# Two transformer layers with three attention branches and a pooled mixing branch

A Trainium2 kernel in raw Bass, and a series of changes to it. Each change is traced through the code, then its result is given.

The kernel runs two layers over 272 tokens, streaming projection weights through `raw` and splitting weights and activations into high and low parts that feed three matmuls per product. `make_plan` gives every stage a position, for most of them slot plus a per-engine offset, and each engine walks its own stages in sorted order. The tensor engine forms projections, sums of squares, scores and transposes in PSUM; the scalar engine squares, lifts and exponentiates; the vector engine adds, rescales and rotates. Shared buffers such as `sq`, `qw`, `rn`, `norm_ps`, `swap_ps` and `pooled` pass from stage to stage under counting semaphores such as `summed`, `stat_done`, `fin_done` and `mixed_ps`. Since every engine is in order, a wait is satisfiable only if its producer does not stand behind something that waits for it.

## The inputs

The reference program's inputs, by name, type and shape:

~~~text
x: float32 [1, 256, 2048]
meta_tokens: float32 [16, 2048]
norm_w: float32 [2, 2048]
w_in: float32 [2, 2048, 5824]
w_out: float32 [2, 2048, 2048]
a_q_norm: float32 [2, 64]
a_k_norm: float32 [2, 64]
a_lambda: float32 [2, 4, 64]
a_subln: float32 [2, 128]
b_q_norm: float32 [2, 128]
b_k_norm: float32 [2, 128]
c_q_lat_norm: float32 [2, 384]
c_kv_lat_norm: float32 [2, 256]
c_w_uq: float32 [2, 384, 768]
c_w_ukv: float32 [2, 256, 1024]
c_q_norm: float32 [2, 192]
c_k_norm: float32 [2, 192]
d_w_group: float32 [2, 4, 128, 128]
d_scale: float32 [2, 512]
~~~

## The kernel

This version passes the check below. Parts that the changes do not touch are left out, as marked.

~~~python
import math
from contextlib import ExitStack
import numpy as np
from concourse import mybir
D_MODEL, SEQ, DEPTH, N_META, GRID_W = 2048, 256, 2, 16, 64
L = N_META + SEQ
EPS = 1e-6
KT = D_MODEL // 128
CK = 4
CHUNK = CK * 256
N_PAIRS = 23
O_PAIRS = D_MODEL // 256
U_CHUNKS = 5
LEAD_PAIRS = 4
SLOTS = 4 * N_PAIRS + U_CHUNKS + 4 * O_PAIRS
ENTRIES = (SLOTS + 1) // 2
RAW, RING, AHEAD = 3, 4, 3
WARM = 5
K_BLOCKS = [(0, 128), (128, 128), (256, L - 256)]
OFF = dict(aq=0, ak=512, av=1024, ag=1536, bq=2048, bk=2560, bv=2816, bg=3072, cq=3584, ckv=3968,
           ckr=4224, cg=4288, du=4800, dg=5312)
PAIRS = [("cq", 0), ("ckv", 0), ("cqr", 2), ("cg", 0), ("cg", 2), ("du", 0), ("du", 2),
         ("aq", 0), ("ak", 0), ("av", 0), ("ag", 0), ("aq", 2), ("ak", 2), ("av", 2), ("ag", 2),
         ("bk", 0), ("bv", 0), ("bq", 0), ("bg", 0), ("bq", 2), ("bg", 2), ("dg", 0), ("dg", 2)]
PC = dict(norm=0, aq=16, ak=17, sub=18, bq=19, bk=21, cq=23, ckv=26, qn=28, qr=30, kn=31, kr=33, dsc=34)
N_PAR = 38
B_HEAD_AT = (0, 2, 1, 3)
PAIRED = ("bq", "bk", "qn", "kn")
N_MATS = 4 * 128
CC = dict(ident=0, ones=128, halves=256, swap32=384, edge=N_MATS,
          **{name: N_MATS + 64 + L * i
             for i, name in enumerate(("cos_a", "sin_a", "neg_b", "cos_b", "sin_b", "cos_c", "sin_c"))})
N_CONST = N_MATS + 64 + 7 * L
def lambda_init(layer):
    return 0.8 - 0.6 * math.exp(-0.3 * layer)
def pair_slot(p):
    return 4 * p + (U_CHUNKS if p >= LEAD_PAIRS else 0)
def pair_end(layer, p):
    return 6 + p if layer == 0 and p < 2 else pair_slot(p) + 3
def out_end(n):
    return pair_slot(N_PAIRS) + (6 + n if n < 2 else 4 * n + 3)
def first_query(layer):
    return N_META if layer == DEPTH - 1 else 0
def query_tiles(layer):
    q0 = first_query(layer)
    return [(q, min(128, L - q)) for q in range(q0, L, 128)]
def summed_with(layer, i):
    tiles = query_tiles(layer)
    if tiles[-1][1] < 128 and i >= len(tiles) - 2:
        return len(tiles) - 2, len(tiles) - 1
    return i, i
OUT_ORDER = (0, 2, 1, 3)
FIRST_STEP = {("c", 0): (5, 3), ("c", 2): (7, 1), ("a", 0): (10, 2), ("a", 1): (12, 1), ("a", 2): (14, 1),
              ("a", 3): (16, 1), ("b", 0): (19, -1), ("b", 2): (21, 0)}
GATE_LATER = {("cg", 0): 5, ("cg", 1): 4, ("cg", 2): 0, ("cg", 3): 2, ("ag", 0): 0, ("ag", 1): 2, ("ag", 2): 2,
              ("ag", 3): 1, ("bg", 0): 0, ("bg", 1): 2, ("bg", 2): 0, ("bg", 3): 1, ("dg", 0): 0, ("dg", 1): 2,
              ("dg", 2): 0, ("dg", 3): 1}
def score_steps(layer):
    n = len(query_tiles(layer))
    first = {key: pair_slot(p) + more for key, (p, more) in FIRST_STEP.items()}
    return [(s0 + 2 * i, b, h, i) for (b, h), s0 in first.items() for i in range(n)]
AT_TENSOR = dict(chunk=0.5, score=0.515, lat_stat=0.595, xsum=0.6, rope_stat=0.6, sub_stat=0.6, mix=0.605, pv=0.61,
                 p_turn=0.863, v_turn=1.817)
AT_SCALAR = dict(rope_fin=-0.166, lat_fin=0.07, mix_out=0.09, lat_pre=0.097, sub_fin=0.1, rope_pre=0.11,
                 y_split=0.205, xscale=0.283, sub_pre=0.439, x_out=0.55, p_out=0.56, gate=0.574, s_exp=0.579,
                 lift=0.6, up_out=0.705, split=0.71, x_square=0.72, y_gate=0.23, lam_exp=0.793, v_out=1.297)
AT_VECTOR = dict(sq_sum=0.2, rope_mid=0.25, s_max=-0.418, lam_dot=-0.35, sub_fin=-0.345, rope_fin=-0.34, lat_fin=0.055, head_out=0.17,
                 y_split=0.19, pool=0.266, xscale=0.283, gate=0.336, s_scale=0.491, x_out=0.512, rescale=0.55,
                 x_add=0.614, split=0.71, lam_out=0.82, y_gate=0.284)
MOVED = {("split", 1, 56): 0.54, ("lift", 1, 2, 1): 0.49, ("lift", 0, 22, 0): -0.39, ("split", 1, 102): 0.87,
         ("rescale", 0, 20, 1): 1.01, ("split", 1, 101): 0.95}
def make_plan(at_engine):
    plan = []
    def at(slot, stage):
        kind = "y_gate" if stage[:2] == ("y_split", "gate") else stage[0]
        if kind in at_engine:
            plan.append((slot + at_engine[kind] + MOVED.get(stage, 0), len(plan), stage))
    for n in (0, 1):
        plan += [(-11, 2 * n, ("split_half", n)), (-11, 2 * n + 1, ("x_half", n))]
    for s in range(1, AHEAD + 1):
        plan.append((-10 + 2 * s, 0, ("split", 0, s)))
    plan += [(-5, 0, ("x_first", 0, 1)), (-3, 0, ("x_first", 0, 2)), (2.9, 0, ("x_first", 0, 3))]
    for g in range(DEPTH * SLOTS):
        at(g, ("chunk", *divmod(g, SLOTS)))
        if AHEAD < g + AHEAD < DEPTH * SLOTS:
            at(g, ("split", *divmod(g + AHEAD, SLOTS)))
    for l in range(DEPTH):
        g0 = l * SLOTS
        if l == 0:
            for c in range(4):
                at(c + 5, ("x_square", l, c))
            for n in range(3):
                at(n + 7, ("x_add", l, n))
            for n, stage in enumerate(("lam_dot", "lam_exp", "lam_out")):
                at(13 + n, (stage, l))
        at(g0 + (2 if l else 10), ("xsum", l))
        at(g0 + (3 if l else 11), ("xscale", l))
        for p, (kind, i0) in enumerate(PAIRS):
            end = g0 + pair_end(l, p)
            for j in (0, 1):
                at(end, ("lift", l, p, j))
                at(end if l else max(11, end), ("rescale", l, p, j))
                s = end + 1 + j
                if kind in ("aq", "ak"):
                    at(s, ("rope_pre", l, kind, i0 + j, j))
                    at(s, ("rope_stat", l, kind, i0 + j))
                    at(s + 1, ("rope_fin", l, kind, i0 + j))
                elif kind in ("bq", "bk"):
                    if j == 0:
                        at(s, ("rope_pre", l, kind, i0 // 2, None))
                        at(s, ("sq_sum", "rope", l, kind, i0 // 2))
                        at(s, ("rope_mid", l, kind, i0 // 2))
                        at(s + 1, ("rope_stat", l, kind, i0 // 2))
                        at(s + 2, ("rope_fin", l, kind, i0 // 2))
                elif kind in ("av", "bv"):
                    at(s, ("v_turn", l, kind, i0 + j, j))
                    at(s + 1, ("v_out", l, kind, i0 + j))
                elif kind in ("ag", "bg", "cg", "dg"):
                    s = end + 1 + GATE_LATER[(kind, i0 + j)]
                    at(s, ("gate", l, kind, i0 + j, j))
                    if kind == "dg":
                        at(s + 1, ("y_split", "gate", l, kind, i0 + j, j))
                elif kind == "du":
                    at(s, ("pool", l, i0 + j, j))
                    at(s + 1, ("mix", l, i0 + j))
                    at(s + 2, ("mix_out", l, i0 + j))
        s = g0 + pair_slot(3)
        for n, key in enumerate(("cq", "ckv")):
            at(s + n, ("lat_pre", l, key))
            at(s + n, ("sq_sum", "lat", l, key))
            at(s + n + 1, ("lat_stat", l, key))
            at(s + n + 2, ("lat_fin", l, key))
            at(s + 2 + 2 * n, ("y_split", "lat_fin", l, key))
        at(s + 4, ("rope_pre", l, "kr", 0, None))
        at(s + 5, ("rope_stat", l, "kr", 0))
        at(s + 6, ("rope_fin", l, "kr", 0))
        for c in range(U_CHUNKS):
            at(s + 4 + c, ("up_out", l, c))
        posts = [("qn", 0), ("kn", 0), ("qr", 0), ("qn", 1), ("kn", 1), ("qr", 1)]
        for n, (key, i) in enumerate(posts):
            s = g0 + pair_slot(4) + 1 + n
            at(s, ("rope_pre", l, key, i, None))
            if key in PAIRED:
                at(s, ("sq_sum", "rope", l, key, i))
            at(s + 1, ("rope_stat", l, key, i))
            at(s + 2, ("rope_fin", l, key, i))
        last = len(query_tiles(l)) - 1
        for n, (s, b, h, i) in enumerate(score_steps(l)):
            s += g0
            at(s, ("score", l, n))
            at(s + 1, ("s_max", l, n))
            at(s + 1, ("s_exp", l, n))
            at(s + 1, ("s_scale", l, n))
            at(s + 2, ("p_turn", l, n))
            at(s + 3, ("p_out", l, n))
            if i < summed_with(l, i)[1]:
                continue
            at(s + 3, ("pv", l, n))
            if b != "a":
                at(s + 4, ("head_out", l, n))
                at(s + 4, ("y_split", "head_out", l, n))
            elif i == last:
                s = sub_slot(l, n, s + 4)
                at(s, ("sub_pre", l, n))
                at(s, ("sub_stat", l, n))
                at(s + 1, ("sub_fin", l, n))
                at(s + 1, ("y_split", "sub_fin", l, n))
        for n in range(O_PAIRS):
            at(g0 + out_end(n), ("x_out", l, n))
    return [("setup", 0)] + [stage for _, _, stage in sorted(plan)]
def sub_slot(l, n, s):
    taken = set()
    for p, (kind, _) in enumerate(PAIRS):
        if kind in ("aq", "ak", "bq", "bk"):
            taken |= {pair_slot(p) + 4, pair_slot(p) + 5}
    while s - l * SLOTS in taken:
        s += 1
    return s
def build(nc, xt, w_stream, params, lam_rows, consts, out):
    F32, F32R = mybir.dt.float32, mybir.dt.float32r
    ALU, ACT, AX = mybir.AluOpType, mybir.ActivationFunctionType, mybir.AxisListType
    ctx = ExitStack()
    def sb(name, shape, dt=F32):
        return ctx.enter_context(nc.sbuf_tensor(name, shape, dt))
    def bank(name):
        return ctx.enter_context(nc.psum_tensor(name, [128, 512], F32))
    def sem(name):
        return ctx.enter_context(nc.semaphore(name))
# ... lines 189 to 201 left out
    g_st = sb("g_st", [128, 4, L])
    c_st = sb("c_st", [128, 8, L])
    row = sb("row", [128, 2, L + 16])
    sq = sb("sq", [128, 4, L])
# ... lines 206 to 227 left out
    def const(name, n=L):
        return con[:, CC[name]:CC[name] + n]
    ident, ones, halves = const("ident", 128), const("ones", 128), const("halves", 128)
    swap = {"c": const("swap32", 128)}
    def pcol(l, name, i=0):
        c = l * N_PAR + PC[name] + i
        return par[:, c:c + 1]
    LATENT = {"cq": (0, 3), "ckv": (3, 2)}
    SCALE = {"a": 64 ** -0.5, "b": 128 ** -0.5, "c": 192 ** -0.5}
    def turned(m, b, nk, nq):
        if m == 0:
            return t_ps[0:nk, 128 * b:128 * b + nq]
        return o_ps[0:nk, 256 + 128 * b:256 + 128 * b + nq] if b < 2 else t_ps[0:nk, 384:384 + nq]
    def square_store(c):
        return (q_st, k_st, g_st)[c][:, :, :] if c < 3 else probs[:, :, :, :].rearrange("p a b t -> p (a b) t")
    def place_in_p_t(l, i):
        first = summed_with(l, i)[0]
        return sum(nq for _, nq in query_tiles(l)[first:i])
    def summed_tile(l, i):
        first, last = summed_with(l, i)
        return query_tiles(l)[first][0], sum(nq for _, nq in query_tiles(l)[first:last + 1])
    def pair_view(t, n):
        w = max(n, 128)
        return t[:, 0:2 * w].rearrange("p (m q) -> p m q", m=2)[:, :, 0:n]
# ... lines 252 to 280 left out
    UP_TILES = 13
    def up_tiles(c):
        return [2, 2, 2, 4, 3][c]
    def up_no(c, j):
        return sum(up_tiles(i) for i in range(c)) + j + 1
    def chunk_size(s):
        kind, a, _ = chunk_kind(0, s)
        return 768 if kind == "up" and a < 3 else CHUNK
# ... lines 289 to 299 left out
    def entry(l, s):
        n = s + (1 if s >= u_end else 0)
        return l * ENTRIES + n // 2, n % 2
# ... lines 303 to 341 left out
    def store_free(l, branch, store, i):
        prev = before[branch]
        if prev == "b":
            return last_step_using(l - 1, prev, store, i) if l else 0
        return last_step_using(l, prev, store, i)
# ... lines 347 to 374 left out
    def parity(*stage):
        return norm_order[stage] % 2
# ... lines 377 to 389 left out
    def swap_taken_value(stage):
        if stage[0] == "rope_stat":
            return fin_no[("rope_fin", *stage[1:])]
        if stage[0] == "v_turn":
            return v_no[stage[1:4]]
        return 4 * stage[1] + stage[2] + 1
    def scaled_of(l, kind, i):
        if kind == "kr":
            return n_scaled[(l, "cqr", 2, 1)]
        return next(n for (ll, k, i0, j), n in n_scaled.items() if ll == l and k == kind and i0 + j == i)
    rope = {"aq": ("a", 64), "ak": ("a", 64), "bq": (None, 128), "bk": (None, 128), "kr": ("c", 64),
            "qr": ("c", 64), "qn": (None, 128), "kn": (None, 128)}
    def rope_source(key, i, j):
        if j is not None:
            return row[:, j, 8:8 + L]
        return rope_target(key, i)
    def rope_target(key, i):
        if key == "aq":
            return q_st[:, i, :]
        if key == "ak":
            return k_st[:, i, :]
        return c_st[:, 5, :] if key == "kr" else c_st[:, 6 + i, :]
    def pair_target(key, i):
        return (q_st if key in ("bq", "qn") else k_st)[:, 2 * i:2 * i + 2, :]
    def pair_source(key, i):
        return row[:, :, 8:8 + L] if key in ("bq", "bk") else pair_target(key, i)
    def twice(a, n):
        return a.unsqueeze(1).broadcast_to([128, 2, n])
    def rope_from(l, key):
        return first_query(l) if key in ("aq", "bq", "qn", "qr") else 0
    def gate_from(l):
        return first_query(l)
    def tile_from(l, kind):
        return first_query(l) if kind in ("aq", "bq", "ag", "bg", "cg", "dg") else 0
    def uses_row(kind):
        return kind not in ("cq", "ckv", "cqr")
    def tile_place(l, p, j):
        kind = PAIRS[p][0]
        if uses_row(kind):
            return row[:, j, 8 + tile_from(l, kind):8 + L]
        return c_st[:, {"cq": j, "ckv": 3 + j, "cqr": (2, 5)[j]}[kind], :]
# ... lines 431 to 463 left out
    def needs_of(branch, h):
        return {"a": [("aq", h), ("ak", h)],
                "b": [("bq", h // 2), ("bk", 0)],
                "c": [("qn", h // 2), ("kn", h // 2), ("qr", h // 2), ("kr", 0)]}[branch]
    def rows_of(kind, i):
        return {"a": 0, "b": 4, "c": 8, "d": 12}[kind] + i
# ... lines 470 to 499 left out
    def bank_of(tile):
        if tile in side:
            l, j = side[tile]
            return (t_ps, o_ps)[j] if l is None else (norm_ps, swap_ps)[j]
        return dense[tile % 2]
    def wait_tile(eng, l, kind, a, j):
        which, n = tile_sem[(l, kind, a, j)]
        eng.wait_ge(which, n)
        return bank_of(tile_no[(l, kind, a, j)])
    block = ctx.enter_context(nc.Block())
    @block.sync
    def _(sp):
        for n in (0, 1):
            at = slice(CHUNK // 2 * n, CHUNK // 2 * n + CHUNK // 2)
            sp.dma_start(raw[:, 0, at], w_stream[0, :, at]).then_inc(s_first[0] if n else s_half, 16)
            sp.dma_start(x[:, 2 * n:2 * n + 2, :], xt[:, 2 * n:2 * n + 2, :]).then_inc(s_x[0] if n else s_x_half, 16)
        for c in range(1, 4):
            at = slice(CHUNK * (c % 2), CHUNK * (c % 2) + CHUNK)
            sp.dma_start(raw[:, c // 2, at], w_stream[c // 2, :, at]).then_inc(s_first[c], 16)
            if c != 2:
                q = (c + 1) // 2
                sp.dma_start(x[:, 4 * q:4 * q + 4, :], xt[:, 4 * q:4 * q + 4, :]).then_inc(s_x[q], 16)
        for e in range(2, DEPTH * ENTRIES):
            if e >= RAW:
                l, n = divmod(e - RAW, ENTRIES)
                s_last = 2 * n + 1 - (1 if 2 * n + 1 >= u_end else 0)
                if 2 * n + 1 == u_end:
                    s_last = u_end - 1
                sp.wait_ge(lo_ready, l * SLOTS + s_last + 1)
            if e % ENTRIES == 0 and e:
                l = e // ENTRIES
                sp.wait_ge(mixed_ps, 4 * l)
                sp.dma_start(d_w[:, :], consts[:, N_CONST + 512 * l:N_CONST + 512 * l + 512]).then_inc(s_dw, 16)
            sp.dma_start(raw[:, e % RAW, :], w_stream[e, :, :]).then_inc(s_raw[e % RAW], 16)
            if e == 2:
                sp.dma_start(x[:, 12:16, :], xt[:, 12:16, :]).then_inc(s_x[3], 16)
            if e == 5:
                sp.dma_start(con[:, 0:N_MATS], consts[:, 0:N_MATS]).then_inc(s_const, 16)
            if e == 6:
                sp.dma_start(con[:, N_MATS:N_CONST], consts[:, N_MATS:N_CONST]).then_inc(s_tab, 16)
                sp.dma_start(lam_in, lam_rows).then_inc(s_lam, 16)
                sp.dma_start(d_w[:, :], consts[:, N_CONST:N_CONST + 512]).then_inc(s_dw, 16)
        q0 = first_query(DEPTH - 1)
        for n in range(O_PAIRS):
            sp.wait_ge(xt_taken, 2 * O_PAIRS * (DEPTH - 1) + 2 * n + 2)
            sp.dma_start(out[:, 2 * n:2 * n + 2, :], x[:, 2 * n:2 * n + 2, q0:L]).then_inc(s_stored, 16)
        sp.wait_ge(s_stored, 16 * O_PAIRS)
    @block.tensor
    def _(pe):
        def warm_up(_):
            pe.wait_ge(warm_zero, 1)
            for _ in range(WARM):
                nc.tensor.matmul(s_ps[0][:, 0:L], g_st[:, 0, 0:128], g_st[:, 1, :], start=True, stop=True)
        def three(ps, whi, wlo, xhi, xlo, first, last):
            nc.tensor.matmul(ps, whi, xhi, start=first, stop=False)
            nc.tensor.matmul(ps, whi, xlo, start=False, stop=False)
            return nc.tensor.matmul(ps, wlo, xhi, start=False, stop=last)
        def bank_for(tile):
            if tile in side:
# ... lines 559 to 563 left out
                else:
                    last = [st for st in swap_list if st[1] == l][-1]
                    pe.wait_ge(takes_swap[last[0]], swap_taken_value(last))
            elif tile >= 2:
                before_it = tile - 2 if tile - 2 not in side else tile - 4
# ... lines 569 to 614 left out
        def up_chunk(l, c, hi, lo):
            if c == 0:
                pe.wait_ge(y_ready, y_count[(l, "cq")])
            if c == 3:
                pe.wait_ge(y_ready, y_count[(l, "ckv")])
# ... lines 620 to 641 left out
        def norm_free(*stage):
            n = norm_order[stage]
            if n:
                pe.wait_ge(rn_ready, n)
        def swap_free(*stage):
            n = swap_order[stage]
            if n:
                prev = swap_list[n - 1]
                pe.wait_ge(takes_swap[prev[0]], swap_taken_value(prev))
        def xsum(l):
            pe.wait_ge(acc_ready, 1 + KT * l)
            pe.wait_ge(s_const, 16)
            norm_free("xsum", l)
            nc.tensor.matmul(norm_ps[:, 0:L], ones, acc[:, :], start=True, stop=True).then_inc(stat_done, 1)
        def rope_stat(l, key, i):
            branch, _ = rope[key]
            t0 = rope_from(l, key)
            if key in PAIRED:
                pe.wait_ge(summed, sum_no[("rope", l, key, i)])
            else:
                pe.wait_ge(pre_done, pre_no[("rope_pre", l, key, i)])
            norm_free("rope_stat", l, key, i)
            sums = nc.tensor.matmul(norm_ps[:, t0:L], halves, sq[:, 2 * parity("rope_stat", l, key, i), t0:L],
                                    start=True, stop=True)
            if branch == "c":
                swap_free("rope_stat", l, key, i)
                sums = nc.tensor.matmul(swap_ps[:, t0:L], swap[branch],
                                        qw[:, parity("rope_stat", l, key, i), t0:L], start=True, stop=True)
            sums.then_inc(stat_done, 1)
        def lat_stat(l, key):
            pe.wait_ge(summed, sum_no[("lat", l, key)])
            norm_free("lat_stat", l, key)
            nc.tensor.matmul(norm_ps[:, 0:L], ones, sq[:, 0, :], start=True, stop=True).then_inc(stat_done, 1)
        def v_turn(l, kind, i, j):
            pe.wait_ge(scaled, scaled_of(l, kind, i))
            swap_free("v_turn", l, kind, i, j)
            for b, (t, n) in enumerate(K_BLOCKS):
                mm = nc.tensor.transpose(swap_ps[0:n, 128 * b:128 * b + 128], row[:, j, 8 + t:8 + t + n], ident)
            mm.then_inc(turned_v, 1)
        def mix(l, g):
            pe.wait_ge(pooled_ready, 4 * l + g + 1)
            if g == 0:
                pe.wait_ge(s_dw, 16 * (l + 1))
            swap_free("mix", l, g)
            nc.tensor.matmul(swap_ps[:, 0:L], d_w[:, 128 * g:128 * g + 128], pooled[:, :],
                             start=True, stop=True).then_inc(mixed_ps, 1)
        def score(l, n):
            _, branch, h, i = score_steps(l)[n]
# ... lines 690 to 697 left out
            else:
                k0 = h if branch == "c" else 0
                parts = [(q_st[:, h, :], k_st[:, k0, :]), (q_st[:, h + 1, :], k_st[:, k0 + 1, :])]
            if branch == "c":
                parts.append((c_st[:, 6 + h // 2, :], c_st[:, 5, :]))
            for n_part, (queries, keys) in enumerate(parts):
                for m in (0, 1):
                    half = slice(64 * m, 64 * m + 64)
                    mm = nc.tensor.matmul(s_ps[m][0:nq, 0:L], queries[half, q:q + nq], keys[half, :],
                                          start=n_part == 0, stop=n_part == len(parts) - 1)
            mm.then_inc(scores_ready, 1)
        def p_turn(l, n):
# ... lines 710 to 715 left out
            for m in range(1 if branch == "a" else 2):
                if m and o_before[k]:
                    pe.wait_ge(o_taken, o_before[k])
                for b, (t, nk) in enumerate(K_BLOCKS):
                    mm = nc.tensor.transpose(turned(m, b, nk, nq),
                                             probs[0:nq, k % 2, m, t:t + nk], ident[0:nq, 0:nq])
            mm.then_inc(turned_p, 1)
# ... lines 723 to 740 left out
        def sub_stat(l, n):
            pe.wait_ge(pre_done, pre_no[("sub_pre", l, n)])
            norm_free("sub_stat", l, n)
            t0 = first_query(l)
            nc.tensor.matmul(norm_ps[:, t0:L], ones, sq[:, 2 * parity("sub_stat", l, n), t0:L],
                             start=True, stop=True).then_inc(stat_done, 1)
        run = dict(setup=warm_up, chunk=chunk, xsum=xsum, rope_stat=rope_stat, lat_stat=lat_stat, v_turn=v_turn, mix=mix,
                   score=score, p_turn=p_turn, pv=pv, sub_stat=sub_stat)
# ... lines 749 to 752 left out
    def _(act):
        own = [0]
        def link(ins):
            own[0] += 1
            ins.then_inc(act_own, 1)
            act.wait_ge(act_own, own[0])
        def signal(ins, which, n):
            ins.then_inc(which, 1)
            act.wait_ge(which, n)
        def setup(_):
            act.dma_start(par[:, :], params).then_inc(s_par, 16)
            nc.scalar.preload_act_table_set("natural_log_exp_and_others")
        def split_half(n):
            at = slice(CHUNK // 2 * n, CHUNK // 2 * n + CHUNK // 2)
            act.wait_ge((s_half, s_first[0])[n], 16)
            signal(nc.scalar.activation(w_hi[:, 0, at], raw[:, 0, at], ACT.Copy), (half_hi, hi_ready)[n], 1)
        def x_half(n):
            if n == 0:
                act.wait_ge(s_par, 16)
            act.wait_ge((s_x_half, s_x[0])[n], 16)
            for kt in (2 * n, 2 * n + 1):
                x_hi(0, kt)
        def x_first(_, c):
            act.wait_ge(s_x[c], 16)
            for kt in range(4 * c, 4 * c + 4):
                x_hi(0, kt)
        def x_square(l, c):
            signal(nc.scalar.activation(square_store(c), x[:, 4 * c:4 * c + 4, :], ACT.Square), sq_x, c + 1)
        def lambda_exp(_):
            act.wait_ge(lam_ready, 1)
            act.wait_ge(tails_zero, 1)
            signal(nc.scalar.activation(lam_sum[:, :], lam_sum[:, :], ACT.Exp), lam_exp, 1)
        def x_tile(l, kt):
            n = KT * (l - 1) + kt
            act.wait_ge(acc_ready, max(1, n))
            signal(nc.scalar.activation(sq[:, kt % 2, :], x[:, kt, :], ACT.Square), sq_x, 4 + n + 1)
            x_hi(l, kt)
        def x_hi(l, kt):
            signal(nc.scalar.activation(h_hi[:, kt, :], x[:, kt, :], ACT.Copy, scale=pcol(l, "norm", kt)),
                   h_hi_ready, KT * l + kt + 1)
        def x_out(l, n):
            if l < DEPTH - 1:
                for kt in (2 * n, 2 * n + 1):
                    act.wait_ge(xt_taken, KT * l + kt + 1)
                    x_tile(l + 1, kt)
# ... lines 798 to 809 left out
        def lift(l, p, j):
# ... lines 811 to 817 left out
            else:
                prev = previous_row(l, p)
                if prev:
# ... lines 821 to 828 left out
                    elif pk[1] == "g":
                        act.wait_ge(gate_done, gate_no[("gate", prev[0], pk, i, j)])
            signal(nc.scalar.activation(tile_place(l, p, j), ps[:, 0:L - tile_from(l, kind)], ACT.Copy), lifted,
                   scaled_no[(l, p, j)])
        def up_out(l, c):
            for j in range(up_tiles(c)):
# ... lines 835 to 839 left out
                elif c == 2:
                    out_, free = c_st[:, 6 + j, q0:L], (scores_ready, store_free(l, "c", "q", j))
                elif c == 3:
                    out_, free = k_st[:, j, :], (scores_ready, store_free(l, "c", "k", j))
# ... lines 844 to 849 left out
                signal(nc.scalar.activation(out_, src, ACT.Copy), up_taken, UP_TILES * l + up_no(c, j))
        def buffers_free(*stage):
            stats, fins = halves_free(*stage)
            if stats > 0:
                act.wait_ge(stat_done, stats)
            if fins:
                act.wait_ge(fin_done, fins)
        def rope_pre(l, key, i, j):
            branch, width = rope[key]
            t0 = rope_from(l, key)
            if key in ("bq", "bk"):
                for t in (0, 1):
                    act.wait_ge(scaled, scaled_of(l, key, 2 * i + t))
            elif key not in ("qn", "kn", "qr"):
                act.wait_ge(scaled, scaled_of(l, key, i))
            buffers_free("rope_stat", l, key, i)
            half = parity("rope_stat", l, key, i)
            if key in PAIRED:
                signal(nc.scalar.activation(sq[:, 2 * half:2 * half + 2, t0:L], pair_source(key, i)[:, :, t0:L],
                                            ACT.Square), pre_done, pre_no[("rope_pre", l, key, i)])
                return
            src = rope_source(key, i, j)[:, t0:L]
            square = nc.scalar.activation(sq[:, 2 * half, t0:L], src, ACT.Square)
            if branch:
                link(square)
                square = nc.scalar.activation(qw[:, half, t0:L], src, ACT.Copy, scale=pcol(l, key))
            signal(square, pre_done, pre_no[("rope_pre", l, key, i)])
        def lat_pre(l, key):
            k0, n = LATENT[key]
            act.wait_ge(scaled, scaled_no[(l, 2, 0) if key == "cq" else (l, 1, 1)])
            buffers_free("lat_stat", l, key)
            signal(nc.scalar.activation(sq[:, 0:n, :], c_st[:, k0:k0 + n, :], ACT.Square), pre_done,
                   pre_no[("lat_pre", l, key)])
        def sub_pre(l, n):
            t0 = first_query(l)
            act.wait_ge(pv_done, sums_before[step_no[(l, n)] + 1])
            buffers_free("sub_stat", l, n)
            signal(nc.scalar.activation(sq[:, 2 * parity("sub_stat", l, n), t0:L], o_ps[:, t0:L], ACT.Square), pre_done,
                   pre_no[("sub_pre", l, n)])
        def inverse_root(stat_stage, fin_stage, width, t0, out_):
            n = norm_order[stat_stage]
            act.wait_ge(stat_done, n + 1)
            if fins_before[fin_stage]:
                act.wait_ge(fin_done, fins_before[fin_stage])
            link(nc.scalar.activation(rn[:, t0:L], norm_ps[:, t0:L], ACT.Ln, scale=1.0 / width, bias=eps_c[:, 0:1]))
            signal(nc.scalar.activation(out_, rn[:, t0:L], ACT.Exp, scale=-0.5), rn_ready, n + 1)
        def xscale(l):
            if l:
                act.wait_ge(scaled, 2 * N_PAIRS * l)
            inverse_root(("xsum", l), ("xscale", l), D_MODEL, 0, rinv[:, :])
        def rope_fin(l, key, i):
            t0 = rope_from(l, key)
            inverse_root(("rope_stat", l, key, i), ("rope_fin", l, key, i), rope[key][1], t0, rn[:, t0:L])
        def lat_fin(l, key):
            k0, n = LATENT[key]
            inverse_root(("lat_stat", l, key), ("lat_fin", l, key), 128 * n, 0, rn[:, :])
        def sub_fin(l, n):
            t0 = first_query(l)
            inverse_root(("sub_stat", l, n), ("sub_fin", l, n), 128, t0, rn[:, t0:L])
        def y_split(*source):
            n, out_, src, ready = y_tile(*source)
            l = source[1]
# ... lines 912 to 916 left out
            signal(nc.scalar.activation(out_(y_hi), src, ACT.Copy), y_hi_done, n)
        def gate(l, kind, i, j):
            t0 = gate_from(l)
            n = gate_no[("gate", l, kind, i, j)]
            act.wait_ge(scaled, scaled_of(l, kind, i))
            act.wait_ge(y_ready, y_count[(l, "ckv")])
# ... lines 923 to 935 left out
        def mix_out(l, g):
            n = 4 * l + g + 1
            act.wait_ge(mixed_ps, n)
            act.wait_ge(y_ready, y_count[(l, "ckv")])
            signal(nc.scalar.activation(c_st[:, g, :], swap_ps[:, 0:L], ACT.Copy, scale=pcol(l, "dsc", g)), mixed, n)
        def s_exp(l, n):
            k = step_no[(l, n)]
# ... lines 943 to 977 left out
    def _(dve):
        own = [0]
        def link(ins):
            own[0] += 1
            ins.then_inc(dve_own, 1)
            dve.wait_ge(dve_own, own[0])
        def signal(ins, which, n):
            ins.then_inc(which, 1)
            dve.wait_ge(which, n)
        def setup(_):
            nc.vector.memset(g_st[:, 0:2, :], 0.0).then_inc(warm_zero, 1)
            link(nc.vector.memset(eps_c[:, :], EPS))
            link(nc.vector.memset(row[:, :, :], 0.0))
            link(nc.vector.memset(v_st[:, 2, :], 0.0))
            nc.vector.memset(p_t[:, :, 2, :], 0.0).then_inc(tails_zero, 1)
        def split_half(n):
            at = slice(CHUNK // 2 * n, CHUNK // 2 * n + CHUNK // 2)
            dve.wait_ge((half_hi, hi_ready)[n], 1)
            signal(nc.vector.tensor_tensor(w_lo[:, 0, at], raw[:, 0, at], w_hi[:, 0, at].bitcast(F32), ALU.subtract),
                   (half_lo, lo_ready)[n], 1)
        def x_half(n):
            if n == 0:
                dve.wait_ge(s_par, 16)
            dve.wait_ge((s_x_half, s_x[0])[n], 16)
            for kt in (2 * n, 2 * n + 1):
                x_lo(0, kt)
        def x_first(_, c):
            dve.wait_ge(s_x[c], 16)
            for kt in range(4 * c, 4 * c + 4):
                x_lo(0, kt)
        def x_add(l, n):
# ... lines 1009 to 1013 left out
            link(nc.vector.tensor_tensor(a[:, 0:2, :], a[:, 0:2, :], a[:, 2:4, :], ALU.add))
            signal(nc.vector.tensor_tensor(acc[:, :], a[:, 0, :], a[:, 1, :], ALU.add), acc_ready, 1)
        def lam_dot(_):
            dve.wait_ge(s_lam, 16)
            for l in range(DEPTH):
                v = lam_in.rearrange("p (l a b d) -> p l a b d", l=DEPTH, a=2, b=2)
                for a in (0, 1):
                    link(nc.vector.tensor_tensor(ta[:, 0:64], v[:, l, a, 0, :], v[:, l, a, 1, :], ALU.mult))
                    link(nc.vector.reduce_sum(lam_sum[:, 2 * l + a:2 * l + a + 1], ta[:, 0:64], AX.X))
            signal(nc.vector.memset(stat[:, :], 0.0), lam_ready, 1)
        def lam_out(_):
            dve.wait_ge(lam_exp, 1)
            for l in range(DEPTH):
                li = lambda_init(l)
                c = slice(l, l + 1)
                link(nc.vector.tensor_tensor(neg_lam[:, c], lam_sum[:, 2 * l + 1:2 * l + 2],
                                             lam_sum[:, 2 * l:2 * l + 1], ALU.subtract))
                link(nc.vector.tensor_scalar(neg_lam[:, c], neg_lam[:, c], -li, None, ALU.add))
                link(nc.vector.tensor_scalar(sub_w[:, c], pcol(l, "sub"), 1.0 - li, None, ALU.mult))
        def x_tile(l, kt):
            n = KT * (l - 1) + kt
            dve.wait_ge(sq_x, 4 + n + 1)
            if kt == 0:
                dve.wait_ge(stat_done, norm_order[("xsum", l - 1)] + 1)
                add = nc.vector.tensor_copy(acc[:, :], sq[:, 0, :])
            else:
                add = nc.vector.tensor_tensor(acc[:, :], acc[:, :], sq[:, kt % 2, :], ALU.add)
            signal(add, acc_ready, 1 + n + 1)
            x_lo(l, kt)
        def x_lo(l, kt):
            n = KT * l + kt
            dve.wait_ge(h_hi_ready, n + 1)
            signal(nc.vector.scalar_tensor_tensor(h_lo[:, kt, :], x[:, kt, :], pcol(l, "norm", kt),
                                                  h_hi[:, kt, :].bitcast(F32), ALU.mult, ALU.subtract),
                   h_ready, n + 1)
        def x_out(l, n):
            t0 = first_query(l)
            for j in (0, 1):
                kt = 2 * n + j
                ps = wait_tile(dve, l, "out", n, j)
                signal(nc.vector.tensor_tensor(x[:, kt, t0:L], x[:, kt, t0:L], ps[:, 0:L - t0], ALU.add),
                       xt_taken, KT * l + kt + 1)
            if l < DEPTH - 1:
                for kt in (2 * n, 2 * n + 1):
                    x_tile(l + 1, kt)
        def split(l, s):
            g = l * SLOTS + s
            e, half = entry(l, s)
            n = chunk_size(s)
            dve.wait_ge(hi_ready, g + 1)
            signal(nc.vector.tensor_tensor(w_lo[:, g % RING, 0:n], raw[:, e % RAW, CHUNK * half:CHUNK * half + n],
                                           w_hi[:, g % RING, 0:n].bitcast(F32), ALU.subtract), lo_ready, g + 1)
        def rescale(l, p, j):
            dve.wait_ge(lifted, scaled_no[(l, p, j)])
            out_ = tile_place(l, p, j)
            dve.wait_ge(rn_ready, norm_order[("xsum", l)] + 1)
            signal(nc.vector.tensor_tensor(out_, out_, rinv[:, tile_from(l, PAIRS[p][0]):L], ALU.mult), scaled,
                   scaled_no[(l, p, j)])
        def sq_sum(what, l, key, i=None):
            n = sum_no[(what, l, key) if i is None else (what, l, key, i)]
            if what == "lat":
                dve.wait_ge(pre_done, pre_no[("lat_pre", l, key)])
                if key == "cq":
                    link(nc.vector.tensor_tensor(sq[:, 1, :], sq[:, 1, :], sq[:, 2, :], ALU.add))
                signal(nc.vector.tensor_tensor(sq[:, 0, :], sq[:, 0, :], sq[:, 1, :], ALU.add), summed, n)
                return
            t0, half = rope_from(l, key), parity("rope_stat", l, key, i)
            dve.wait_ge(pre_done, pre_no[("rope_pre", l, key, i)])
            a, b = sq[:, 2 * half, t0:L], sq[:, 2 * half + 1, t0:L]
            signal(nc.vector.tensor_tensor(a, a, b, ALU.add), summed, n)
        def rope_mid(l, key, i):
            t0 = rope_from(l, key)
            n = L - t0
            out_, t = pair_target(key, i)[:, :, t0:L], tab[:, :, t0:L]
            tables = con[:, CC["neg_b"]:CC["neg_b"] + 3 * L].rearrange("p (a t) -> p a t", a=3)
            x1, x2 = (twice(row[:, j, 8 + t0:8 + L], n) for j in (0, 1))
            free = max(store_free(l, "b", key[-1], 2 * i + j) for j in (0, 1))
            if free:
                dve.wait_ge(scores_ready, free)
            link(nc.vector.scalar_tensor_tensor(t, x1, pcol(l, key, 0), tables[:, 1:3, t0:L], ALU.mult, ALU.mult))
            signal(nc.vector.scalar_tensor_tensor(out_, x2, pcol(l, key, 1), tables[:, 0:2, t0:L],
                                                  ALU.mult, ALU.mult), rotated, mid_no[(l, key, i)])
            link(nc.vector.tensor_tensor(out_, out_, t, ALU.add))
        def pair_fin(l, key, i):
            t0 = rope_from(l, key)
            out_ = pair_target(key, i)[:, :, t0:L]
            dve.wait_ge(rn_ready, norm_order[("rope_stat", l, key, i)] + 1)
            if key in ("bq", "bk"):
                last = nc.vector.tensor_tensor(out_, out_, twice(rn[:, t0:L], L - t0), ALU.mult)
            else:
                for j in (0, 1):
                    o = out_[:, j, :]
                    last = nc.vector.scalar_tensor_tensor(o, o, pcol(l, key, j), rn[:, t0:L], ALU.mult, ALU.mult)
                    if j == 0:
                        link(last)
            signal(last, fin_done, fin_no[("rope_fin", l, key, i)])
        def rope_fin(l, key, i):
            if key in PAIRED:
# ... lines 1112 to 1116 left out
            if branch:
# ... lines 1118 to 1120 left out
                if branch == "a":
                    dve.wait_ge(pre_done, pre_no[("rope_pre", l, key, i)])
                    partner = ta[:, t0:L]
                    link(nc.vector.stream_shuffle(partner, qw[:, half, t0:L], [d ^ 8 for d in range(32)]))
                else:
                    dve.wait_ge(stat_done, norm_order[("rope_stat", l, key, i)] + 1)
                link(nc.vector.tensor_tensor(ta[:, t0:L], partner, sin, ALU.mult))
                link(nc.vector.tensor_tensor(tb[:, t0:L], qw[:, half, t0:L], cos, ALU.mult))
                link(nc.vector.tensor_tensor(tb[:, t0:L], tb[:, t0:L], ta[:, t0:L], ALU.add))
                if branch == "a":
                    free = store_free(l, branch, key[-1], i)
                    if free:
                        dve.wait_ge(scores_ready, free)
            dve.wait_ge(rn_ready, norm_order[("rope_stat", l, key, i)] + 1)
            last = nc.vector.tensor_tensor(out_, tb[:, t0:L], rn[:, t0:L], ALU.mult)
            signal(last, fin_done, fin_no[("rope_fin", l, key, i)])
        def y_split(*source):
            n, out_, src, _ = y_tile(*source)
            dve.wait_ge(y_hi_done, n)
            signal(nc.vector.tensor_tensor(out_(y_lo), src, out_(y_hi).bitcast(F32), ALU.subtract), y_ready, n)
        def lat_fin(l, key):
            k0, n = LATENT[key]
            dve.wait_ge(rn_ready, norm_order[("lat_stat", l, key)] + 1)
            for k in range(k0, k0 + n):
                ins = nc.vector.scalar_tensor_tensor(c_st[:, k, :], c_st[:, k, :], pcol(l, key, k - k0), rn[:, :],
# ... lines 1146 to 1157 left out
        def head_out(l, n):
            _, b, h, i = score_steps(l)[n]
            q, nq = summed_tile(l, i)
            k = step_no[(l, n)]
            dve.wait_ge(pv_done, sums_before[k + 1])
            signal(nc.vector.tensor_tensor(pair_view(yt, nq), pair_view(o_ps, nq), g_st[:, h:h + 2, q:q + nq],
                                           ALU.mult), o_taken, o_before[k] + 1)
        def gate(l, kind, i, j):
            t0 = gate_from(l)
            n = gate_no[("gate", l, kind, i, j)]
# ... lines 1168 to 1225 left out
        for stage, *what in vector_plan:
            if stage in ("rope_mid", "rope_fin") and not waited[0]:
                dve.wait_ge(s_tab, 16)
                waited[0] = True
            if stage in run:
                run[stage](*what)
    ctx.close()
def constants():
    def table(pos, dim, theta):
        inv = np.float32(theta) ** (-np.arange(0, dim, 2, dtype=np.float32) / np.float32(dim))
        ang = (pos.astype(np.float32)[:, None] * inv[None, :].astype(np.float32)).astype(np.float32)
        c, s = np.cos(ang.astype(np.float64)).T, np.sin(ang.astype(np.float64)).T
        return np.concatenate([c, c]), np.concatenate([-s, s])
    out = np.zeros((128, N_CONST), np.float32)
    def put(name, a):
        out[:, CC[name]:CC[name] + a.shape[1]] = a
# ... lines 1242 to 1250 left out
    cols = np.concatenate([np.arange(N_META), np.tile(np.arange(GRID_W), SEQ // GRID_W)])
# ... lines 1252 to 1269 left out
B_HALVES = [list(range(a, a + 32)) + list(range(a + 64, a + 96)) for a in (0, 32)]
def pack_weights(w_in, w_out, uq, ukv):
    stream = np.zeros((DEPTH * ENTRIES, 128, 2, CHUNK), w_in.dtype)
    for l in range(DEPTH):
        wi = w_in[l].reshape(KT, 128, -1)
        wo = w_out[l].reshape(KT, 128, -1)[[0, 1, 2, 3] + [4 + h for h in B_HEAD_AT] + list(range(8, KT))]
        n = l * 2 * ENTRIES
        def add(block):
            nonlocal n
            b = block.transpose(1, 0, 2).reshape(128, -1)
            stream[n // 2, :, n % 2, :b.shape[1]] = b
            n += 1
# ... lines 1282 to 1315 left out
    def put(name, a):
        a = a.reshape(DEPTH, -1, 128).transpose(2, 0, 1)
        par[:, :, PC[name]:PC[name] + a.shape[2]] = a
# ... lines 1319 to 1335 left out
def kernel(**inputs):
# ... lines 1337 to 1349 left out
    args = [nc.dram_tensor(f"{n}_dram", a.shape, mybir.dt.from_np(a.dtype), kind="ExternalInput").ap()
            for n, a in arrays.items()]
    out = nc.dram_tensor("out_dram", (128, KT, SEQ), mybir.dt.float32, kind="ExternalOutput").ap()
# ... lines 1353 to 1357 left out
~~~

## The check

Each version is built for the chip and then run in the instruction-level simulator with its race detector on. The run must end, and the outputs must be finite and agree with the reference within bounds. A version can fail by a data race (a PSUM bank conflict among them), a semaphore race, a deadlock, NaN or inf, wrong values, a read of memory that it has not written, or a refusal by the build. The simulator fills memory that was never written with NaN and refuses most reads of bytes that still belong to an earlier tile.

## Change 1, to the kernel above

~~~diff
--- before.py
+++ after.py
@@ -50,7 +50,7 @@
         return len(tiles) - 2, len(tiles) - 1
     return i, i
 OUT_ORDER = (0, 2, 1, 3)
-FIRST_STEP = {("c", 0): (5, 3), ("c", 2): (7, 1), ("a", 0): (10, 2), ("a", 1): (12, 1), ("a", 2): (14, 1),
+FIRST_STEP = {("c", 0): (5, 3), ("c", 2): (7, 3), ("a", 0): (10, 2), ("a", 1): (12, 1), ("a", 2): (14, 1),
               ("a", 3): (16, 1), ("b", 0): (19, -1), ("b", 2): (21, 0)}
 GATE_LATER = {("cg", 0): 5, ("cg", 1): 4, ("cg", 2): 0, ("cg", 3): 2, ("ag", 0): 0, ("ag", 1): 2, ("ag", 2): 2,
               ("ag", 3): 1, ("bg", 0): 0, ("bg", 1): 2, ("bg", 2): 0, ("bg", 3): 1, ("dg", 0): 0, ("dg", 1): 2,
@@ -92,7 +92,7 @@
             for n in range(3):
                 at(n + 7, ("x_add", l, n))
             for n, stage in enumerate(("lam_dot", "lam_exp", "lam_out")):
-                at(13 + n, (stage, l))
+                at(10 + n, (stage, l))
         at(g0 + (2 if l else 10), ("xsum", l))
         at(g0 + (3 if l else 11), ("xscale", l))
         for p, (kind, i0) in enumerate(PAIRS):
@@ -119,7 +119,7 @@
                     s = end + 1 + GATE_LATER[(kind, i0 + j)]
                     at(s, ("gate", l, kind, i0 + j, j))
                     if kind == "dg":
-                        at(s + 1, ("y_split", "gate", l, kind, i0 + j, j))
+                        at(s + 2, ("y_split", "gate", l, kind, i0 + j, j))
                 elif kind == "du":
                     at(s, ("pool", l, i0 + j, j))
                     at(s + 1, ("mix", l, i0 + j))
@@ -136,9 +136,9 @@
         at(s + 6, ("rope_fin", l, "kr", 0))
         for c in range(U_CHUNKS):
             at(s + 4 + c, ("up_out", l, c))
-        posts = [("qn", 0), ("kn", 0), ("qr", 0), ("qn", 1), ("kn", 1), ("qr", 1)]
+        posts = [("qn", 0), ("kn", 0), ("qr", 0), ("qr", 1), ("qn", 1), ("kn", 1)]
         for n, (key, i) in enumerate(posts):
-            s = g0 + pair_slot(4) + 1 + n
+            s = g0 + pair_slot(4) + 1 + n + (2 if i else 0)
             at(s, ("rope_pre", l, key, i, None))
             if key in PAIRED:
                 at(s, ("sq_sum", "rope", l, key, i))
@@ -534,10 +534,10 @@
             if e == 2:
                 sp.dma_start(x[:, 12:16, :], xt[:, 12:16, :]).then_inc(s_x[3], 16)
             if e == 5:
+                sp.dma_start(lam_in, lam_rows).then_inc(s_lam, 16)
                 sp.dma_start(con[:, 0:N_MATS], consts[:, 0:N_MATS]).then_inc(s_const, 16)
             if e == 6:
                 sp.dma_start(con[:, N_MATS:N_CONST], consts[:, N_MATS:N_CONST]).then_inc(s_tab, 16)
-                sp.dma_start(lam_in, lam_rows).then_inc(s_lam, 16)
                 sp.dma_start(d_w[:, :], consts[:, N_CONST:N_CONST + 512]).then_inc(s_dw, 16)
         q0 = first_query(DEPTH - 1)
         for n in range(O_PAIRS):
@@ -671,7 +671,8 @@
         def lat_stat(l, key):
             pe.wait_ge(summed, sum_no[("lat", l, key)])
             norm_free("lat_stat", l, key)
-            nc.tensor.matmul(norm_ps[:, 0:L], ones, sq[:, 0, :], start=True, stop=True).then_inc(stat_done, 1)
+            nc.tensor.matmul(norm_ps[:, 0:L], ones, sq[:, 0 if key == "cq" else 1, :],
+                             start=True, stop=True).then_inc(stat_done, 1)
         def v_turn(l, kind, i, j):
             pe.wait_ge(scaled, scaled_of(l, kind, i))
             swap_free("v_turn", l, kind, i, j)
@@ -877,8 +878,12 @@
         def lat_pre(l, key):
             k0, n = LATENT[key]
             act.wait_ge(scaled, scaled_no[(l, 2, 0) if key == "cq" else (l, 1, 1)])
-            buffers_free("lat_stat", l, key)
-            signal(nc.scalar.activation(sq[:, 0:n, :], c_st[:, k0:k0 + n, :], ACT.Square), pre_done,
+            if key == "cq":
+                buffers_free("lat_stat", l, key)
+            else:
+                act.wait_ge(summed, sum_no[("lat", l, "cq")])
+            first = 0 if key == "cq" else 1
+            signal(nc.scalar.activation(sq[:, first:first + n, :], c_st[:, k0:k0 + n, :], ACT.Square), pre_done,
                    pre_no[("lat_pre", l, key)])
         def sub_pre(l, n):
             t0 = first_query(l)
@@ -1075,7 +1080,10 @@
                 dve.wait_ge(pre_done, pre_no[("lat_pre", l, key)])
                 if key == "cq":
                     link(nc.vector.tensor_tensor(sq[:, 1, :], sq[:, 1, :], sq[:, 2, :], ALU.add))
-                signal(nc.vector.tensor_tensor(sq[:, 0, :], sq[:, 0, :], sq[:, 1, :], ALU.add), summed, n)
+                    last = nc.vector.tensor_tensor(sq[:, 0, :], sq[:, 0, :], sq[:, 1, :], ALU.add)
+                else:
+                    last = nc.vector.tensor_tensor(sq[:, 1, :], sq[:, 1, :], sq[:, 2, :], ALU.add)
+                signal(last, summed, n)
                 return
             t0, half = rope_from(l, key), parity("rope_stat", l, key, i)
             dve.wait_ge(pre_done, pre_no[("rope_pre", l, key, i)])
~~~

The change reschedules the lambda stages, the index-1 `posts`, the second `c` score pair and the `dg` `y_split`, loads `lam_in` earlier, and moves the `ckv` squares to `sq[:, 1:3, :]`. Two things are to be checked: whether the `summed` wait in `lat_pre` covers every earlier access to the rows `ckv` overwrites, and whether all engines can follow the new `posts` order through `swap_ps`.

For `cq`, `lat_pre` squares three tiles into `sq[:, 0:3, :]`, and `sq_sum` adds row 2 into row 1, then row 1 into row 0, with `summed` on the second add. `ckv` now writes rows 1 and 2. The last accesses to those rows are the two adds, the first held by `link`, so the wait on `sum_no[("lat", l, "cq")]` covers both. The `cq` matmul reads row 0, which no `ckv` instruction writes. The `ckv` sum lands in row 1, the row `lat_stat` reads.

`("qr", 1)` starts at slot 21 + 1 + 3 + 2 = 27: `rope_stat` stands at 28.6 on the tensor engine, `rope_fin` at 28.66 on the vector engine. `pool` for blocks 0 and 1 stands at 29.266 and 30.266, the first `mix` at 30.605. `swap_free` makes that `mix` wait for the `("qr", 1)` finish, which precedes both pools. `qn` and `kn` have branch `None` and never use `swap_ps`; the `rope_stat` of `("kn", 1)` at 30.6 needs a sum made at 29.2. Each of these waits points to an earlier stage.

Verdict: it passes the check.

Result: the version passed the check.

## Change 2, on top of change 1

~~~diff
--- before.py
+++ after.py
@@ -136,7 +136,7 @@
         at(s + 6, ("rope_fin", l, "kr", 0))
         for c in range(U_CHUNKS):
             at(s + 4 + c, ("up_out", l, c))
-        posts = [("qn", 0), ("kn", 0), ("qr", 0), ("qr", 1), ("qn", 1), ("kn", 1)]
+        posts = [("qn", 0), ("kn", 0), ("qr", 0), ("qn", 1), ("kn", 1), ("qr", 1)]
         for n, (key, i) in enumerate(posts):
             s = g0 + pair_slot(4) + 1 + n + (2 if i else 0)
             at(s, ("rope_pre", l, key, i, None))
~~~

The change puts `("qr", 1)` back behind `("qn", 1)` and `("kn", 1)` in `posts`, keeping the two-slot delay of the index-1 entries. Two things are to be checked: whether `rope_stat` and `rope_fin` for `("qr", 1)` and the `pool` and `mix` stages share `swap_ps` and `pooled` without a cycle of waits, and whether the second `c` pair's scores follow all three `rope_fin` results.

`("qr", 1)` is now entry 5, at slot 21 + 1 + 5 + 2 = 29. Its `rope_stat` stands at 30.6 on the tensor engine and its `rope_fin` at 31 - 0.34 = 30.66 on the vector engine. The first `du` pair ends at slot 28, which puts `mix` for block 0 at 30.605 and `pool` for blocks 0 and 1 at 29.266 and 30.266. The stage before `mix` 0 in `swap_ps` is therefore this `rope_stat`, and `swap_free` holds `mix` 0 until `fin_done` reaches its `rope_fin` number. `pooled` is one buffer, read as `pooled[:, :]` for every block, so `pool` 1 has to wait until `mixed_ps` is 1.

The circle closes: `pool` 1 waits for `mix` 0; `mix` 0 waits for the `rope_fin` of `("qr", 1)`; that `rope_fin` stands behind `pool` 1 on the in-order vector engine, 30.66 after 30.266.

The second `c` pair's scores start at 36.515, behind the three finishes at 28.66, 29.66 and 30.66. That order is right, but the engines stop before it.

Verdict: it deadlocks.

Result: the version deadlocked.

~~~text
DeadlockException: Deadlock detected!
simulate(): machine quiescent with 41 timeline(s) still parked — deadlock:
  core 0 I-102: parked on SemWait { wait: SyncWait { sync_type: semaphore, id: 123, ant_name: Some("lo_ready"), wait_mode: sem_ge_imm, wait_value: Some(35), wait_reg: None }, receive_overhead_ns: 0 }
  core 0 I-11511: parked on SemWait { wait: SyncWait { sync_type: semaphore, id: 143, ant_name: Some("mixed_ps"), wait_mode: sem_ge_imm, wait_value: Some(1), wait_reg: None }, receive_overhead_ns: 7 }
  core 0 I-11513: parked on DeviceAcquire { device: Engine { engine: DVE, component: WAIT_STAGE }, role: OTHER, parts: DeviceParts { mask: 65535, mode: 0 } }
  core 0 I-1200: parked on DeviceAcquire { device: Engine { engine: PE, component: WAIT_STAGE }, role: OTHER, parts: DeviceParts { mask: 65535, mode: 0 } }
[cut]
~~~

## Change 3, on top of change 1

~~~diff
--- before.py
+++ after.py
@@ -1080,10 +1080,7 @@
                 dve.wait_ge(pre_done, pre_no[("lat_pre", l, key)])
                 if key == "cq":
                     link(nc.vector.tensor_tensor(sq[:, 1, :], sq[:, 1, :], sq[:, 2, :], ALU.add))
-                    last = nc.vector.tensor_tensor(sq[:, 0, :], sq[:, 0, :], sq[:, 1, :], ALU.add)
-                else:
-                    last = nc.vector.tensor_tensor(sq[:, 1, :], sq[:, 1, :], sq[:, 2, :], ALU.add)
-                signal(last, summed, n)
+                signal(nc.vector.tensor_tensor(sq[:, 0, :], sq[:, 0, :], sq[:, 1, :], ALU.add), summed, n)
                 return
             t0, half = rope_from(l, key), parity("rope_stat", l, key, i)
             dve.wait_ge(pre_done, pre_no[("rope_pre", l, key, i)])
~~~

The change makes `sq_sum` add `sq[:, 1, :]` into `sq[:, 0, :]` for both latent keys, leaving `lat_pre` and `lat_stat` unchanged. Two things are to be checked: whether the row of `sq` that `lat_stat` multiplies for `ckv` holds the sum of both `ckv` squares, and whether the write of `sq[:, 0, :]` for `ckv` is ordered after the `cq` matmul's read.

`lat_pre` for `ckv` still uses `first = 1` and squares its two tiles into rows 1 and 2 of `sq`. `lat_stat` still multiplies `sq[:, 1, :]`. The new `sq_sum` skips the `if key == "cq"` line for `ckv` and adds row 1 into row 0, so row 1 holds the first square alone. The mean for `ckv` lacks its second tile, a value fault.

The same add writes `sq[:, 0, :]`, which the `cq` matmul reads. That matmul stands at 13.595 on the tensor engine; the `ckv` add stands at 13.2 on the vector engine. The add waits only for `pre_done`. The `lat_pre` behind that count waited for `scaled` and for `summed` of `cq`, which the vector engine gives before the matmul; `buffers_free` is called for `cq` only. No wait reaches the matmul's `stat_done`.

The Trainium skill's page "Trainium Architecture — The Big Picture" says engines run in parallel and synchronize only through semaphores. The write to row 0 therefore races with the read. It is met first, because the values are compared only after the run ends.

Verdict: it fails with a data race.

Result: the version failed with a data race.

~~~text
RaceCondition: Single-core race (core 0)
WRITE(sq) without proper synchronization with prior op READ(sq) which is PE instruction #343, but this WRITE is only synchronized with PE instructions through #294.
Prior Instruction I-724 :  PE Matmult wait:S[rn_ready]>=1 out=[dt.float32@norm_ps_set:[[512, 128], [1, 272]]] in=[dt.float32@sq_set:[[1088, 128], [1, 272]], dt.float32@con_set+128:[[2480, 128], [1, 128]]] start_tensor_calc=True stop_tensor_calc=True tile_size=(128, 128) tile_position=(0, 0)  update:S[stat_done]++1
Current Instruction I-11304 : DVE TensorTensor wait:S[pre_done]>=2 out=[dt.float32@sq_set:[[1088, 128], [1, 272]]] in=[dt.float32@sq_set:[[1088, 128], [1, 272]], dt.float32@sq_set+272:[[1088, 128], [1, 272]]] op=AluOpType.add  update:S[summed]++1
~~~

## Change 4, to the kernel above

~~~diff
--- before.py
+++ after.py
@@ -50,7 +50,7 @@
         return len(tiles) - 2, len(tiles) - 1
     return i, i
 OUT_ORDER = (0, 2, 1, 3)
-FIRST_STEP = {("c", 0): (5, 3), ("c", 2): (7, 1), ("a", 0): (10, 2), ("a", 1): (12, 1), ("a", 2): (14, 1),
+FIRST_STEP = {("c", 0): (5, 3), ("c", 2): (7, 3), ("a", 0): (10, 2), ("a", 1): (12, 1), ("a", 2): (14, 1),
               ("a", 3): (16, 1), ("b", 0): (19, -1), ("b", 2): (21, 0)}
 GATE_LATER = {("cg", 0): 5, ("cg", 1): 4, ("cg", 2): 0, ("cg", 3): 2, ("ag", 0): 0, ("ag", 1): 2, ("ag", 2): 2,
               ("ag", 3): 1, ("bg", 0): 0, ("bg", 1): 2, ("bg", 2): 0, ("bg", 3): 1, ("dg", 0): 0, ("dg", 1): 2,
@@ -92,7 +92,7 @@
             for n in range(3):
                 at(n + 7, ("x_add", l, n))
             for n, stage in enumerate(("lam_dot", "lam_exp", "lam_out")):
-                at(13 + n, (stage, l))
+                at(10 + n, (stage, l))
         at(g0 + (2 if l else 10), ("xsum", l))
         at(g0 + (3 if l else 11), ("xscale", l))
         for p, (kind, i0) in enumerate(PAIRS):
@@ -119,7 +119,7 @@
                     s = end + 1 + GATE_LATER[(kind, i0 + j)]
                     at(s, ("gate", l, kind, i0 + j, j))
                     if kind == "dg":
-                        at(s + 1, ("y_split", "gate", l, kind, i0 + j, j))
+                        at(s + 2, ("y_split", "gate", l, kind, i0 + j, j))
                 elif kind == "du":
                     at(s, ("pool", l, i0 + j, j))
                     at(s + 1, ("mix", l, i0 + j))
@@ -136,9 +136,9 @@
         at(s + 6, ("rope_fin", l, "kr", 0))
         for c in range(U_CHUNKS):
             at(s + 4 + c, ("up_out", l, c))
-        posts = [("qn", 0), ("kn", 0), ("qr", 0), ("qn", 1), ("kn", 1), ("qr", 1)]
+        posts = [("qn", 0), ("kn", 0), ("qr", 0), ("qr", 1), ("qn", 1), ("kn", 1)]
         for n, (key, i) in enumerate(posts):
-            s = g0 + pair_slot(4) + 1 + n
+            s = g0 + pair_slot(4) + 1 + n + (2 if i else 0)
             at(s, ("rope_pre", l, key, i, None))
             if key in PAIRED:
                 at(s, ("sq_sum", "rope", l, key, i))
@@ -534,10 +534,10 @@
             if e == 2:
                 sp.dma_start(x[:, 12:16, :], xt[:, 12:16, :]).then_inc(s_x[3], 16)
             if e == 5:
+                sp.dma_start(lam_in, lam_rows).then_inc(s_lam, 16)
                 sp.dma_start(con[:, 0:N_MATS], consts[:, 0:N_MATS]).then_inc(s_const, 16)
             if e == 6:
                 sp.dma_start(con[:, N_MATS:N_CONST], consts[:, N_MATS:N_CONST]).then_inc(s_tab, 16)
-                sp.dma_start(lam_in, lam_rows).then_inc(s_lam, 16)
                 sp.dma_start(d_w[:, :], consts[:, N_CONST:N_CONST + 512]).then_inc(s_dw, 16)
         q0 = first_query(DEPTH - 1)
         for n in range(O_PAIRS):
@@ -671,7 +671,8 @@
         def lat_stat(l, key):
             pe.wait_ge(summed, sum_no[("lat", l, key)])
             norm_free("lat_stat", l, key)
-            nc.tensor.matmul(norm_ps[:, 0:L], ones, sq[:, 0, :], start=True, stop=True).then_inc(stat_done, 1)
+            nc.tensor.matmul(norm_ps[:, 0:L], ones, sq[:, 0 if key == "cq" else 1, :],
+                             start=True, stop=True).then_inc(stat_done, 1)
         def v_turn(l, kind, i, j):
             pe.wait_ge(scaled, scaled_of(l, kind, i))
             swap_free("v_turn", l, kind, i, j)
~~~

The change reschedules the lambda, `posts`, `c` score and `dg` `y_split` stages, loads `lam_in` earlier, and has `lat_stat` read `sq[:, 1, :]` for `ckv`. Two things are to be checked: whether all engines can follow the new `posts` order through `swap_ps`, and whether the row `lat_stat` reads for `ckv` holds the full sum that `lat_pre` and `sq_sum` produce.

`("qr", 1)` starts at slot 27, so its `rope_stat` stands at 28.6 on the tensor engine and its `rope_fin` at 28.66 on the vector engine. The pools of the first `du` pair follow at 29.266 and 30.266, and the first `mix` at 30.605. The `swap_free` of that `mix` waits for a finish that precedes both pools. `("qn", 1)` and `("kn", 1)` have branch `None` and leave `swap_ps` alone. The new order can be followed.

`LATENT["ckv"]` is `(3, 2)`, and `lat_pre` here writes `sq[:, 0:n, :]`: row 0 gets the square of `c_st[:, 3, :]`, row 1 that of `c_st[:, 4, :]`. `sq_sum` for `ckv` adds row 1 into row 0 and leaves row 1 as it was. The full sum is in row 0, but `lat_stat` now multiplies `sq[:, 1, :]`, the second square alone.

The read of row 1 stays behind its write, since `lat_stat` still waits for `summed`, and the next write of `sq` stands behind `lat_fin`, which waits for `stat_done`. `lat_fin` divides one tile's sum by 128 * 2, so `rn` is wrong and both `ckv` latent tiles are scaled wrongly.

Verdict: it gives wrong values.

Result: the version gave wrong values.

~~~text
output 0 (1, 256, 2048): relative error 2.936e-01 (under 2e-2 is asked for); farthest at (0, 106, 794): 6.055692672729492 for -123.02924346923828
~~~

## Change 5, to the kernel above

~~~diff
--- before.py
+++ after.py
@@ -671,7 +671,8 @@
         def lat_stat(l, key):
             pe.wait_ge(summed, sum_no[("lat", l, key)])
             norm_free("lat_stat", l, key)
-            nc.tensor.matmul(norm_ps[:, 0:L], ones, sq[:, 0, :], start=True, stop=True).then_inc(stat_done, 1)
+            nc.tensor.matmul(norm_ps[:, 0:L], ones, sq[:, 0 if key == "cq" else 1, :],
+                             start=True, stop=True).then_inc(stat_done, 1)
         def v_turn(l, kind, i, j):
             pe.wait_ge(scaled, scaled_of(l, kind, i))
             swap_free("v_turn", l, kind, i, j)
~~~

The change makes `lat_stat` multiply `sq[:, 1, :]` instead of `sq[:, 0, :]` when the key is `ckv`. Two things are to be checked: whether the row read for `ckv` holds the sum that `sq_sum` signals through `summed`, and whether the next writer of `sq[:, 1, :]` waits on `stat_done` for this matmul.

`lat_pre` for `ckv` takes `k0, n` as 3 and 2 and writes the squares of `c_st[:, 3, :]` and `c_st[:, 4, :]` into rows 0 and 1 of `sq`. `sq_sum` runs its first add only for `cq`; for `ckv` its one add puts row 0 plus row 1 into `sq[:, 0, :]` and raises `summed`. Row 1 is only read. `lat_stat` waits for that `summed` count but now multiplies `sq[:, 1, :]`, the square of one tile out of two.

After the matmul, the scalar engine reaches `lat_fin` for `ckv` at 15.07, where `inverse_root` waits `stat_done` for `n + 1`. Its next write to any row of `sq` is `rope_pre` for `kr` at 16.11, and row 1 is reused later still. No write overtakes the read, so nothing is unordered.

What remains is the value. `inverse_root` scales by 1 / 256 for a sum over 128 features, giving a mean square that omits half its terms. `lat_fin` multiplies both `ckv` tiles by that `rn`, and the wrong scale goes through `y_split` into the up projection.

Verdict: it gives wrong values.

Result: the version gave wrong values.

~~~text
output 0 (1, 256, 2048): relative error 2.936e-01 (under 2e-2 is asked for); farthest at (0, 106, 794): 6.055607795715332 for -123.03059387207031
~~~

## Change 6, on top of change 1

~~~diff
--- before.py
+++ after.py
@@ -50,7 +50,7 @@
         return len(tiles) - 2, len(tiles) - 1
     return i, i
 OUT_ORDER = (0, 2, 1, 3)
-FIRST_STEP = {("c", 0): (5, 3), ("c", 2): (7, 3), ("a", 0): (10, 2), ("a", 1): (12, 1), ("a", 2): (14, 1),
+FIRST_STEP = {("c", 0): (5, 3), ("c", 2): (7, 1), ("a", 0): (10, 2), ("a", 1): (12, 1), ("a", 2): (14, 1),
               ("a", 3): (16, 1), ("b", 0): (19, -1), ("b", 2): (21, 0)}
 GATE_LATER = {("cg", 0): 5, ("cg", 1): 4, ("cg", 2): 0, ("cg", 3): 2, ("ag", 0): 0, ("ag", 1): 2, ("ag", 2): 2,
               ("ag", 3): 1, ("bg", 0): 0, ("bg", 1): 2, ("bg", 2): 0, ("bg", 3): 1, ("dg", 0): 0, ("dg", 1): 2,
~~~

The change starts the scores of the second `c` head pair two slots earlier, at offset 1 after `pair_slot(7)`. Two things are to be checked: whether `rope_fin` for the index-1 `qn`, `kn` and `qr` comes before those scores on every engine's plan, and whether `probs`, `s_ps`, `o_ps` and the `y_split` buffers are still handed over in an order all engines can follow.

`pair_slot(7)` is 33, so the second `c` pair's first step is at slot 34 and its `score` at 34.515. The index-1 posts start at 27, 28 and 29. Their `rope_stat` stages stand at 28.6, 29.6 and 30.6; their `rope_fin` stages at 28.66, 29.66 and 30.66 on the vector engine, and 28.834, 29.834 and 30.834 on the scalar engine. All that `needs_of` names precedes the score on every engine.

In layer 0 the first pair's steps are at 28, 30 and 32, so 34 keeps the spacing of 2. `s_exp` of step 32 stands at 33.579, ahead of the score that refills `s_ps`. `probs` alternates by `k % 2`: step 34 reuses the half of step 30, whose `p_turn` is at 32.863, ahead of `s_exp` at 35.579.

The first pair's last `pv` is at 35.61 and its `head_out` at 36.17, both before step 34's `p_turn` at 36.863, which waits `o_taken`. Its `y_split` at 36.205 and 36.19 empties `yt` before the next `head_out` at 38.17. Layer 1 has two tiles per pair, so its gap is wider.

Verdict: it passes the check.

Result: the version passed the check.
